# A change to a kernel

A Trainium2 kernel in Tile for eight cores. Each change is traced through the code before it is run; then its result is given, and at the end why.

## The inputs

From the reference program:

~~~python
D_MODEL = 1024
BATCH = 1
SEQ = 2048
DEPTH = 1
DEC_BATCH = 1
DEC_SEQ = 512
PAST_LEN = 128
HEAD_DIM = 64
A_HEADS = 8
A_WIDTH = A_HEADS * HEAD_DIM
B_HEADS = 4
B_QK_WIDTH = 2 * B_HEADS * HEAD_DIM
B_WIDTH = B_HEADS * 2 * HEAD_DIM
D_MIX = A_WIDTH + B_WIDTH
IN_SPLITS = (A_WIDTH, A_WIDTH, A_WIDTH, A_WIDTH, B_QK_WIDTH, B_QK_WIDTH, B_WIDTH, B_WIDTH)
D_IN_PROJ = A_WIDTH * 4 + B_QK_WIDTH * 2 + B_WIDTH * 2
DILATED_PATTERNS = ((128, 1), (512, 4), (2048, 16))
BAND_BLOCK = 64
DENSE_Q_BLOCK = 128
ROPE_THETA = 500000.0
ROPE_DIM = HEAD_DIM // 4
NORM_EPS = 1e-6
MASK_VALUE = -1e30
kernel_name = "hybrid_dilated_diff_encoder"
_drawn_inputs = setup_float32
def setup_float32(seed: int = 0) -> dict:
    key = jax.random.key(0)
    ks = jax.random.split(key, 16)
    f32 = jnp.float32
    return {
        "x_prompt": jax.random.normal(ks[0], (BATCH, SEQ, D_MODEL), f32),
        "x_sample": jax.random.normal(ks[1], (DEC_BATCH, DEC_SEQ, D_MODEL), f32),
        "c_prompt": jax.random.normal(ks[2], (BATCH, D_MODEL), f32),
        "c_sample": jax.random.normal(ks[3], (DEC_BATCH, D_MODEL), f32),
        "w_in": jax.random.normal(ks[4], (DEPTH, D_MODEL, D_IN_PROJ), f32) * D_MODEL ** -0.5,
        "w_out": jax.random.normal(ks[5], (DEPTH, D_MIX, D_MODEL), f32) * D_MIX ** -0.5,
        "g_pre": 1.0 + 0.02 * jax.random.normal(ks[6], (DEPTH, D_MODEL), f32),
        "g_post": 1.0 + 0.02 * jax.random.normal(ks[7], (DEPTH, D_MODEL), f32),
        "w_ada": jax.random.normal(ks[8], (DEPTH, D_MODEL, 3 * D_MODEL), f32) * (0.5 * D_MODEL ** -0.5),
        "b_ada": 0.01 * jax.random.normal(ks[9], (DEPTH, 3 * D_MODEL), f32),
        "lam_q1": 0.1 * jax.random.normal(ks[10], (DEPTH, HEAD_DIM), f32),
        "lam_k1": 0.1 * jax.random.normal(ks[11], (DEPTH, HEAD_DIM), f32),
        "lam_q2": 0.1 * jax.random.normal(ks[12], (DEPTH, HEAD_DIM), f32),
        "lam_k2": 0.1 * jax.random.normal(ks[13], (DEPTH, HEAD_DIM), f32),
        "g_sub": 1.0 + 0.02 * jax.random.normal(ks[14], (DEPTH, 2 * HEAD_DIM), f32),
    }
def setup_float32(seed=0):
    import zlib
    import numpy as np
    out = dict(_drawn_inputs(seed))
    spreads = {}
    factors = {'g_pre': 6.734,
     'g_post': 8.0,
     'b_ada': 3.918,
     'lam_q1': 8.0,
     'lam_q2': 3.569,
     'g_sub': 8.0}
    for name, (base, spread) in spreads.items():
        noise = np.random.default_rng([zlib.crc32(name.encode()), seed]).standard_normal(out[name].shape)
        drawn = base * np.exp(spread * noise) if base else spread * noise
        out[name] = __import__('jax').numpy.asarray(drawn.astype(out[name].dtype))
    for name, factor in factors.items():
        out[name] = (out[name] * factor).astype(out[name].dtype)
    return out
def setup_inputs():
    return {k: jnp.asarray(v).astype(jnp.bfloat16) for k, v in setup_float32(0).items()}
~~~

## The kernel

This version passes the check below. Parts that the changes do not touch are left out, as marked.

~~~python
import math
import numpy as np
import concourse.bass as bass
import concourse.tile as tile
from concourse import mybir
F32 = mybir.dt.float32
BF = mybir.dt.bfloat16
HF = mybir.dt.float16
ALU = mybir.AluOpType
ACT = mybir.ActivationFunctionType
AX = mybir.AxisListType
GROUP = [list(range(8))]
D = 1024
NT = 20
PO = 256
SO = 256 + 2048 + 256 + 64
PADDED = SO + 512 + 64
EPS = 1e-6
NEG = -1e30
SCALE = 0.125
def input_shard_spec():
    return {
        "w_ada": (None, None, ("core_a", "core_b", "hbm")),
        "b_ada": (None, ("core_a", "core_b", "hbm")),
    }
# ... lines 26 to 50 left out
    band = np.abs(c - n) <= 64
# ... lines 52 to 59 left out
PEN = {'vown': -1.0, 'mm': -0.31, 'tr': -0.63,
       'max': -0.39, 'dmax': 0.38, 'dfin': 0.11, 'gates': 0.38, 'exp': 0.35, 'av': 0.55,
       'dil': 0.53, 'fin0': 0.66, 'fin1': 0.64, 'fin2': -12.14, 'x': -14.79, 'late': 0.0, 'values': 0.0, 'max1': 0.28, 'max2': 0.56}
class Order:
    GAP = 0.12
    def __init__(self, **slots):
        self.free = dict.fromkeys(("PE", "A", "V", "P", "Y", "Q"), 0.0)
        self.ev, self.held = {}, {}
        self.slots = {k: [0.0] * n for k, n in slots.items()}
        self.threads, self.pending = [], []
    def add(self, gen, pen=0.0):
        self.threads.append([pen, gen, next(gen, None)])
# ... lines 72 to 86 left out
    def part(self, u, i, t):
# ... lines 88 to 102 left out
        for name, lat in u.get("sets", {}).items():
            self.ev[name] = max(self.ev.get(name, 0.0), t + lat)
    def run(self, until=None):
        while (self.threads or self.pending) and not (until and until()):
            best = None
# ... lines 108 to 132 left out
def kernel(tc, ins, outs):
    nc = tc.nc
    V, S, G, T, Y = nc.vector, nc.scalar, nc.gpsimd, nc.tensor, nc.sync
    lam_init = 0.8 - 0.6 * math.exp(0.0)
    import contextlib
    with contextlib.ExitStack() as st:
        P1 = st.enter_context(tc.tile_pool(name="const", bufs=1))
        W2 = st.enter_context(tc.tile_pool(name="work", bufs=2))
        PB = st.enter_context(tc.tile_pool(name="psb", bufs=2, space=bass.MemoryType.PSUM))
        PX = st.enter_context(tc.tile_pool(name="psx", bufs=2, space=bass.MemoryType.PSUM))
        PS = st.enter_context(tc.tile_pool(name="pss", bufs=2, space=bass.MemoryType.PSUM))
        early = contextlib.ExitStack()
        PE_ = early.enter_context(tc.tile_pool(name="early", bufs=1))
        WE = early.enter_context(tc.tile_pool(name="earlywork", bufs=2))
        DR = st.enter_context(tc.tile_pool(name="dr", bufs=1, space=bass.MemoryType.DRAM))
# ... lines 148 to 152 left out
        idf = P1.tile([128, 128], F32, name="idf")
        G.memset(idf[:], 0.0)
        G.affine_select(out=idf[:], in_=idf[:], compare_op=ALU.not_equal, fill=1.0, base=0,
                        pattern=[[-1, 128]], channel_multiplier=1)
        mhalf = P1.tile([128, 4], F32, name="mhalf")
        G.memset(mhalf[:], -0.5)
        crow = PE_.tile([16, 128], BF, name="crow")
        S.dma_start(crow[0:8, :], ins["c_prompt"][0].rearrange("(k p) -> k p", p=128))
        S.dma_start(crow[8:16, :], ins["c_sample"][0].rearrange("(k p) -> k p", p=128))
        wada = PE_.tile([128, 8, 384], BF, name="wada", tag="wh")
        Y.dma_start(wada[:], ins["w_ada"][0].rearrange("(k p) c -> p k c", p=128))
        xo = PE_.tile([128, 3, D], BF, name="xo", tag="xv")
        rows = (128, 128, 64)
        def xrow(c):
            return xp[0, bass.ds(pid * 64 + 512 * c, 64), :] if c < 4 else xs[0, bass.ds(pid * 64, 64), :]
# ... lines 168 to 170 left out
        bada = P1.tile([2, 384], BF, name="bada")
        Y.dma_start(bada[:], ins["b_ada"][0:1, :].to_broadcast([2, 384]))
        gpre = PE_.tile([8, 128], BF, name="gpre")
        Y.dma_start(gpre[:], ins["g_pre"][0].rearrange("(k p) -> k p", p=128))
# ... lines 175 to 177 left out
        wv = P1.tile([128, 8, D], BF, name="wv", tag="wgv")
        Y.dma_start(wv[:, :, 0:512], w_r[:, :, 1024:1536])
        gpost = P1.tile([128, D], BF, name="gpost", tag="gp")
        Y.dma_start(gpost[:], ins["g_post"][0:1, :].to_broadcast([128, D]))
        lamv = P1.tile([128, 4, 64], BF, name="lamv")
        gsT = P1.tile([128, 1], BF, name="gsT")
        gs8 = P1.tile([128, 1], F32, name="gs8")
        nlam = P1.tile([128, 1], F32, name="nlam")
        lt = P1.tile([128, 2, 64], F32, name="lt")
        l2 = P1.tile([128, 2], F32, name="l2")
        gd = DR.tile([48, 128], F32, name="gd")
        for j, n in enumerate(("lam_q1", "lam_k1", "lam_q2", "lam_k2")):
            Y.dma_start(lamv[:, j, :], ins[n][0:1, :].to_broadcast([128, 64]))
        Y.dma_start(gsT[:], ins["g_sub"][0].unsqueeze(1))
        modall = PE_.tile([48, 128], F32, name="modall")
        halla = PE_.tile([128, 8, 8, 128], HF, name="halla")
        hallb = PE_.tile([128, 8, 8, 192], HF, name="hallb")
        vrecv = P1.tile([128, 8, 3, 194], BF, name="vrecv")
        recv0 = P1.tile([128, 8, 192], HF, name="recv0")
        recv1 = P1.tile([128, 8, 192], HF, name="recv1")
        recv2 = P1.tile([64, 8, 192], HF, name="recv2")
# ... lines 199 to 201 left out
        block = contextlib.ExitStack()
        cc, sems = None, []
        def open_block(n, shared):
            nonlocal cc
            cc = block.enter_context(tc.collective(replica_groups=GROUP, sems=n, shared_outs=shared))
            sems[:] = list(cc.sems)
        open_block(6, [modall[:], hb_f, ha_f, vr_f, recv0[:]])
        def send(out_t, in_t, **pattern):
            rs, c = sems.pop(0), cc
            inc = c.remote_dma_broadcast_einops(out_t, in_t, remote_sem=rs, **pattern)
            return lambda: c.wait_inc(rs, inc, acquire=[out_t])
        idh = P1.tile([128, 128], HF, name="idh")
        V.tensor_copy(idh[:], idf[:])
        nidf = P1.tile([128, 128], HF, name="nidf")
        V.tensor_scalar(nidf[:], idf[:], -1.0, None, op0=ALU.mult)
        idb = P1.tile([128, 128], BF, name="idb")
        V.tensor_copy(idb[:], idf[:])
        cth = P1.tile([16, 128], F32, name="cth")
        S.activation(cth[:], crow[:], ACT.Tanh, scale=0.5)
        csil = P1.tile([16, 128], HF, name="csil")
        V.scalar_tensor_tensor(csil[:], cth[:], 1.0, crow[:], op0=ALU.add, op1=ALU.mult)
        ps = PS.tile([128, 16], HF, name="ps", tag="sm")
        T.transpose(ps[:], csil[:], idh[0:16, 0:16])
        cT = P1.tile([128, 16], HF, name="cT")
        V.tensor_copy(cT[:], ps[:])
        psm = PS.tile([2, 384], F32, name="psm", tag="sm")
        for k in range(8):
            T.matmul(psm[:], cT[:, k::8], wada[:, k, :], start=(k == 0), stop=(k == 7))
        mod = P1.tile([2, 384], F32, name="mod")
        xn = PE_.tile([128, 3, D], HF, name="xn")
        pts = {}
        def own_norm(j):
            r = rows[j]
            junk = W2.tile([128, D], BF, name="junk", tag="junk")
            ss = W2.tile([128, 1], F32, name="ss")
            S.activation(junk[0:r, :], xo[0:r, j, :], ACT.Square, accum_out=ss[0:r, :])
            V.tensor_scalar(ss[0:r, :], ss[0:r, :], 1.0 / D, EPS, op0=ALU.mult, op1=ALU.add)
            G.tensor_tensor(ss[0:r, :], ss[0:r, :], mhalf[0:r, 0:1], op=ALU.pow)
            V.tensor_scalar(xn[0:r, j, :], xo[0:r, j, :], ss[0:r, :], None, op0=ALU.mult)
            pt = PX.tile([128, 8, 128], HF, name="pt", tag="ex") if j == 1 else PB.tile([128, 8, 128], HF, name="pt", tag="big")
            pts[j] = pt
            for k in range(8):
                T.transpose(pt[:, k, 0:r], xn[0:r, j, 128 * k:128 * k + 128], idh[0:r, 0:r])
        own_norm(0)
        V.scalar_tensor_tensor(mod[:], psm[:], 0.5, bada[:], op0=ALU.mult, op1=ALU.add)
        send(modall[:], mod[:], repeat="R s (b f) -> S (R s b) f", sizes=dict(b=3))()
        psg = PS.tile([128, 8], BF, name="psg", tag="sm")
        T.transpose(psg[:], gpre[:], idb[0:8, 0:8])
        own_norm(2)
        own_norm(1)
        gpT = P1.tile([128, 8], F32, name="gpT")
        V.tensor_copy(gpT[:], psg[:])
        V.tensor_copy(wv[0:1, 0, 512:513], mod[0:1, 0:1])
        Y.dma_start(wv[:, :, 512:1024], w_r[:, :, 3072:3584])
        psa = PS.tile([128, 48], F32, name="psa", tag="sm")
        T.transpose(psa[:], modall[:], idf[0:48, 0:48])
        modT = P1.tile([128, 2, 24], F32, name="modT")
        V.tensor_copy(modT[:].rearrange("p s (r b) -> p r s b", b=3), psa[:].rearrange("p (r s b) -> p r s b", r=8, s=2))
        sc = P1.tile([128, 2, 8], F32, name="sc")
        V.scalar_tensor_tensor(sc[:], modT[:, :, 8:16], 1.0, gpT[:].unsqueeze(1).to_broadcast([128, 2, 8]),
                               op0=ALU.add, op1=ALU.mult)
        hTa = P1.tile([128, 8, 128], HF, name="hTa", tag="ha")
        hTb = P1.tile([128, 8, 192], HF, name="hTb", tag="hb")
        dst = {0: (hTb, 0, 0), 1: (hTa, 0, 0), 2: (hTb, 128, 1)}
        def own_h(j):
            r = rows[j]
            ht, off, sq = dst[j]
            for k in range(8):
                if j == 2:
                    S.activation(ht[:, k, off:off + r], pts[j][:, k, 0:r], ACT.Identity,
                                 bias=modT[:, sq, k:k + 1], scale=sc[:, sq, k:k + 1])
                else:
                    V.tensor_scalar(ht[:, k, off:off + r], pts[j][:, k, 0:r], sc[:, sq, k:k + 1],
                                    modT[:, sq, k:k + 1], op0=ALU.mult, op1=ALU.add)
        own_h(0)
        wq = PE_.tile([128, 8, 256], BF, name="wq")
# ... lines 278 to 281 left out
        rt = PE_.tile([128, NT, 32], F32, name="rt")
        Y.dma_start(rt[:], rt_d[:, :, :])
        mk_d = nc.inline_tensor(_masks(), name="dil_masks")
        mk = P1.tile([128, 1152], BF, name="mk")
        Y.dma_start(mk[:], mk_d[:, :])
        mW, mF, mH, cH = mk[:, 0:256], mk[:, 256:384], mk[:, 384:512], mk[:, 512:640]
        mK = mk[:, 640:1152]
        vsend = PE_.tile([128, 8, 3, 194], BF, name="vsend", tag="xv")
        G.memset(vsend[64:128, :, 2, :], 0.0)
# ... lines 291 to 295 left out
        got_a = send(ha_f, hTa[:].rearrange("p k t -> p (k t)"), repeat="R p f -> S p R f")
        V.tensor_scalar(gs8[:], gsT[:], 0.5 * (1.0 - lam_init), None, op0=ALU.mult)
        V.tensor_tensor(lt[:], lamv[:, 0::2, :], lamv[:, 1::2, :], op=ALU.mult)
        V.tensor_reduce(l2[:], lt[:], axis=AX.X, op=ALU.add)
        S.activation(l2[:], l2[:], ACT.Exp)
        V.tensor_tensor(nlam[:], l2[:, 1:2], l2[:, 0:1], op=ALU.subtract)
        V.tensor_scalar(nlam[:], nlam[:], -lam_init, None, op0=ALU.add)
        Y.dma_start(gd[:, :], modall[:])
        lowQA = P1.tile([128, 2560], HF, name="lowQA")
        lowKA = P1.tile([128, PADDED], HF, name="lowKA")
        upQA = P1.tile([128, 2560], HF, name="upQA")
        upKA = P1.tile([128, PADDED], HF, name="upKA")
        lowQB = P1.tile([128, 2560], HF, name="lowQB")
        lowKB = P1.tile([128, 2560], HF, name="lowKB")
        upQB = P1.tile([128, 2560], HF, name="upQB")
        upKB = P1.tile([128, 2560], HF, name="upKB")
        zer = P1.tile([128, 5, 65], BF, name="zer")
# ... lines 313 to 320 left out
        vd = DR.tile([PADDED, 65], BF, name="vd")
# ... lines 322 to 325 left out
        vsd = DR.tile([512, 129], BF, name="vsd")
        vBs = P1.tile([128, 4, 129], BF, name="vBs")
        got_b()
        got_a()
        od = Order(big=2, ex=2, sm=2, PT=2, qk=3, pe=6, fin=2, tt=1)
        od.free.update(PE=15.0, A=17.0, V=18.5, P=30.0, Y=19.0, Q=36.0)
        od.ev.update(hTb=17.2, hTa=18.5, wv0=11.0, wv1=17.5, hallb=27.0, halla=36.0, wq=27.0, zero=0.0)
        def unit(emit, st, **kw):
            if not isinstance(emit, list):
                emit, st = [emit], [st]
            return dict(emit=emit, st=st, **kw)
        def th_vown():
            for j in (0, 2, 1):
                for n in range(2):
                    def emit(j=j, n=n):
                        r = rows[j]
                        ht, off, sq = dst[j]
                        pv = PB.tile([128, 512], F32, name="pv", tag="big")
                        for k in range(8):
                            T.matmul(pv[0:r], ht[:, k, off:off + r], wv[:, k, 512 * n:512 * n + 512],
                                     start=(k == 0), stop=(k == 7))
                        if n == 0:
                            S.copy(vsend[0:r, :, j, 0:64], pv[0:r].rearrange("p (h e) -> p h e", h=8))
                        else:
                            vb = pv[0:r].rearrange("p (h e) -> p h e", h=4)
                            V.tensor_copy(vsend[0:r, 0::2, j, 65:193], vb)
                            S.copy(vsend[0:r, 1::2, j, 65:193], vb)
                    yield unit(emit, [("PE", 2.1), ("A", .5)] if n == 0 else [("PE", 2.1), ("V", .6), ("A", .5)],
                               deps=["hTa" if j == 1 else "hTb", "wv%d" % n], slot="big",
                               sets={"vown": 0.0} if (j, n) == (1, 1) else {})
            def emit():
                send(vr_f, vsend[:].rearrange("p r t f -> p r (t f)"), rearrange="R P S F -> S P R F")()
            yield unit(emit, [("P", .1), ("Q", 3.3)], deps=["vown"], sets={"vrecv": 2.0})
        hS = PE_.tile([128, 8, 512], HF, name="hS", tag="wh")
        def th_hs():
            def emit():
                for k in range(0, 8, 2):
                    V.tensor_copy(hS[:, k:k + 2, :].rearrange("p k (r t) -> p k r t", r=8),
                                  hallb[:, :, k:k + 2, 128:192].rearrange("p r k t -> p k r t"))
            yield unit(emit, [("V", 1.4)], deps=["hallb"], sets={"hS": 0.0})
        qks = {}
        def th_mm():
            for g in (4, 0, 1, 2, 3):
                for h in range(2):
                    def emit(g=g, h=h):
                        if h == 0:
                            qks[g] = WE.tile([128, 4, 256], HF, name="qk", bufs=3)
                        pp = PX.tile([128, 2, 256], F32, name="pp", tag="ex")
                        for v in range(2):
                            u = 2 * h + v
                            for k in range(8):
                                hh = hS[:, k, 128 * u:128 * u + 128] if g == 4 else \
                                    (hallb if g < 2 else halla)[:, (4 * g + u) % 8, k, 0:128]
                                T.matmul(pp[:, v, :], hh, wq[:, k, :], start=(k == 0), stop=(k == 7))
                        S.copy(qks[g][:, 2 * h:2 * h + 2, :], pp[:])
# ... lines 381 to 383 left out
        def th_tr():
            for g in (4, 0, 1, 2, 3):
                def rope(g=g):
                    t0 = 4 * g
                    x = qks[g][:].rearrange("p t (h e) -> p t h e", h=4)
                    t1 = WE.tile([128, 4, 4, 16], F32, name="t1")
                    t2 = WE.tile([128, 4, 4, 16], F32, name="t2")
                    cs = rt[:, t0:t0 + 4, :].unsqueeze(2)
                    G.tensor_tensor(t1[:], x[:, :, :, 0:16], cs[:, :, :, 0:16].to_broadcast([128, 4, 4, 16]), op=ALU.mult)
                    G.tensor_tensor(t2[:, :, :, 0:8], x[:, :, :, 8:16], cs[:, :, :, 16:24].to_broadcast([128, 4, 4, 8]), op=ALU.mult)
                    G.tensor_tensor(t2[:, :, :, 8:16], x[:, :, :, 0:8], cs[:, :, :, 24:32].to_broadcast([128, 4, 4, 8]), op=ALU.mult)
                    G.tensor_tensor(x[:, :, :, 0:16], t1[:], t2[:], op=ALU.add)
                yield unit(rope, [("P", 2.3)], deps=["mm%d" % g], sets={"rope%d" % g: 0.0})
                def trans(a, g=g):
                    def tokview(tl, off, rows_):
                        if g == 4:
                            return tl[rows_, off + (0 if off else 2048):][:, 0:512]
                        w = tl[rows_, off:off + 2048].rearrange("p (c r i) -> p c r i", c=4, r=8)
                        return w[:, 2 * (g // 2):2 * (g // 2) + 2, 4 * (g % 2):4 * (g % 2) + 4, :]
# ... lines 403 to 405 left out
                    tp = PS.tile([128, 4, 128], HF, name="tp", tag="sm")
                    for u in range(4):
                        T.transpose(tp[:, u, :], qks[g][:, u, 128 * a:128 * a + 128], idh[:])
                    def src(rows_, plain):
                        if g == 4 or plain:
                            return tp[rows_].rearrange("p a b -> p (a b)")
                        return tp[rows_].rearrange("p r (h i) -> p h r i", h=2)
# ... lines 413 to 430 left out
        def th_values():
            def emit():
                for t in range(2):
                    for h in range(2):
                        c = PO + 1024 * t + 512 * h
                        Y.dma_start(vd[c:c + 512, :].rearrange("(r i) d -> i r d", i=64),
                                    vrecv[64 * h:64 * h + 64, :, t, 0:65])
                Y.dma_start(vd[SO:SO + 512, :].rearrange("(r i) d -> i r d", i=64), vrecv[0:64, :, 2, 0:65])
                Y.dma_start(vsd[:, :].rearrange("(r i) d -> i r d", i=64), vrecv[0:64, :, 2, 65:194])
            yield unit(emit, [("Y", 3.5)], deps=["vrecv", "tr3"], sets={"vd": 2.0})
        wg = P1.tile([128, 8, D], BF, name="wg", tag="wgv")
        GT = P1.tile([128, 8, 320], BF, name="GT")
        wo_box = []
        def th_gates():
            def emit():
                S.dma_start(wg[:, :, 0:512], w_r[:, :, 1536:2048])
                S.dma_start(wg[:, :, 512:1024], w_r[:, :, 3584:4096])
            yield unit(emit, [("A", 1.2), ("Q", 6.3)], deps=["vown"], sets={"wg": 2.0})
            for f in range(8):
                x = {}
                def emit(f=f, x=x):
                    pg = PS.tile([128, 320], F32, name="pg", tag="sm")
                    for k in range(8):
                        T.matmul(pg[:, 0:128], wg[:, k, 128 * f:128 * f + 128], hTa[:, k, :], start=(k == 0), stop=(k == 7))
                    for k in range(8):
                        T.matmul(pg[:, 128:320], wg[:, k, 128 * f:128 * f + 128], hTb[:, k, :], start=(k == 0), stop=(k == 7))
                    x["pg"] = pg
                def emit2(f=f, x=x):
                    pg = x["pg"]
                    th = W2.tile([128, 320], F32, name="th")
                    S.activation(th[:], pg[:], ACT.Tanh, scale=0.5)
                    xg = W2.tile([128, 320], BF, name="xg")
                    S.activation(xg[:], pg[:], ACT.Copy, scale=gs8[:] if f >= 4 else 0.5)
                    G.tensor_scalar(th[:], th[:], 1.0, None, op0=ALU.add)
                    G.tensor_tensor(GT[:, f, :], th[:], xg[:], op=ALU.mult)
                yield unit([emit, emit2], [[("PE", 1.4)], [("A", .75), ("P", 1.7)]], deps=["wg"], slot="sm",
                           sets={"G": 0.0} if f == 7 else {})
            def emit():
                wo = P1.tile([128, 8, D], BF, name="wo", tag="wgv")
                wo_box.append(wo)
                Y.dma_start(wo[:], ins["w_out"][0].rearrange("(k p) c -> p k c", p=128))
            yield unit(emit, [("Y", .6), ("Q", 6.3)], deps=["G"], sets={"wo": 2.0})
        def cols(base, start, n, step):
            a = base + start
            return slice(a, a + (n - 1) * step + 1, step)
# ... lines 476 to 488 left out
        QO = (0, 2048)
        KO = (PO, SO)
        def qsel(tl, seq, kind, d):
            b = d.get("b", 0)
            return tl[:, cols(QO[seq], d["r"] + 128 * b * d["dil"], 128, d["dil"])]
        def ksel(tl, seq, kind, d, start, n):
            return tl[:, cols(KO[seq], d["r"] + start * d["dil"], n, d["dil"])]
        mAs = [P1.tile([128, 48], HF, name="mA0"), P1.tile([128, 8], HF, name="mA1")]
        def span(kind, d):
            lo, hi = 0, 256 if kind == "W" else 128
            if kind == "W":
                lo = 64 if d["b"] == 0 else 0
                hi = 192 if d["b"] == d["L"] - 1 else 256
            return lo, hi
        def dil_max_group(seq, kind, grp, x):
            w = 256 if kind == "W" else 128
            x["pm"] = pm = PB.tile([128, 2, 512], F32, name="pm", tag="big")
            for i, d in enumerate(grp):
                lo, hi = span(kind, d)
                start = 128 * d["b"] - 64 if kind == "W" else 0
                half, o = i % 2, (i // 2) * w
                q, k = (upQA[64:128], upKA[64:128]) if half else (lowQA[0:64], lowKA[0:64])
                T.matmul(pm[:, half, o + lo:o + hi], qsel(q, seq, kind, d),
                         ksel(k, seq, kind, d, start + lo, hi - lo), start=True, stop=True)
        def dil_max_red(seq, kind, grp, x):
            w = 256 if kind == "W" else 128
            m, pm = mAs[seq], x["pm"]
            mask = {"W": mW, "F": mF, "H": mH}[kind]
            for i, d in enumerate(grp):
                lo, hi = span(kind, d)
                half, o = i % 2, (i // 2) * w
                jk = W2.tile([128, 256], BF, name="jk")
                V.tensor_tensor_reduce(out=jk[:, lo:hi], in0=pm[:, half, o + lo:o + hi], in1=mask[:, lo:hi],
                                       scale=1.0, scalar=-3e38, op0=ALU.add, op1=ALU.max,
                                       accum_out=m[:, d["mi"]:d["mi"] + 1])
        def dil_units(seq, groups, deps):
            for gi, (kind, grp) in enumerate(groups):
                x = {}
                yield unit([lambda kind=kind, grp=grp, x=x: dil_max_group(seq, kind, grp, x),
                            lambda kind=kind, grp=grp, x=x: dil_max_red(seq, kind, grp, x)],
                           [[("PE", .42)], [("V", 1.4 if kind == "W" else .95)]], deps=deps, slot="big", sets={"dm%d_%d" % (seq, gi): 0.0})
        def dil_fin(seq):
# ... lines 531 to 533 left out
            def one():
                x["pr"] = pr = PB.tile([n, 2, 512], F32, name="pr", tag="big")
# ... lines 536 to 539 left out
                if seq == 0:
                    x["p2"] = p2 = PS.tile([n, 512], F32, name="pr2", tag="sm")
                    for i in range(32):
                        T.matmul(p2[:, 16 * i:16 * i + 16], nidf[:, i::32], m[:, 32:48], start=True, stop=True)
                with tc.high_priority():
                    if seq == 0:
                        mm1 = P1.tile([n, 512], F32, name="mm1")
                        V.tensor_copy(mm1[:], pr[:, 0, :])
                        V.tensor_tensor(mm1[:], mm1[:], pr[:, 1, :], op=ALU.min)
                        mh = P1.tile([n, 512], HF, name="mh")
# ... lines 550 to 559 left out
        ngs = [P1.tile([128, 4], HF, name="ng%d" % a) for a in range(5)]
        mxs = [P1.tile([128, 4, 2], F32, name="mx%d" % a) for a in range(4)]
        def max_units(a, hh):
            c0 = 512 * a
            for u in range(0, 4, 2 if a == 4 else 1):
                x = {}
                def emit2(u=u, x=x):
                    pm = x["pm"]
                    if a == 4:
                        V.tensor_reduce(ngs[a][:, u:u + 2], pm[:], axis=AX.X, op=ALU.max, negate=True)
                    else:
                        V.tensor_reduce(mxs[a][:, u, hh:hh + 1], pm[:].rearrange("p a b -> p (a b)"), axis=AX.X, op=ALU.max)
                def emit(u=u, x=x):
                    q = slice(c0 + 128 * u, c0 + 128 * u + 128)
                    pm = PB.tile([128, 2, 512], F32, name="pm", tag="big")
                    x["pm"] = pm
                    if a == 4:
                        q2 = slice(c0 + 128 * u + 128, c0 + 128 * u + 256)
                        T.matmul(pm[:, 0, :], lowQB[0:64, q], lowKB[0:64, 2048:2560], start=True, stop=True)
                        T.matmul(pm[:, 1, :], upQB[64:128, q2], upKB[64:128, 2048:2560], start=True, stop=True)
                    else:
                        k = 1024 * hh
                        T.matmul(pm[:, 0, :], lowQB[0:64, q], lowKB[0:64, k:k + 512], start=True, stop=True)
                        T.matmul(pm[:, 1, :], upQB[64:128, q], upKB[64:128, k + 512:k + 1024], start=True, stop=True)
                deps = ["B4"] if a == 4 else ["B%d" % g for g in range(2 * max(hh, a // 2) + 2)]
                yield unit([emit, emit2], [[("PE", .42)], [("V", 1.13)]], deps=deps, slot="big", sets={"mx%d%d%d" % (a, hh, u): 0.0})
        def max_fin(a):
            c0 = 512 * a
            x = {}
            def emit():
                if a < 4:
                    V.tensor_reduce(ngs[a][:], mxs[a][:], axis=AX.X, op=ALU.max, negate=True)
            yield unit(emit, [("V", .1)], sets={"ng%d" % a: 0.0},
                       deps=["mx%d0%d" % (a, u) for u in (0, 2)] if a == 4 else ["mx%d%d%d" % (a, h, u) for h in range(2) for u in range(4)])
            def emit():
                pr = PS.tile([1, 512], HF, name="prb", tag="sm")
                for u in range(4):
                    T.transpose(pr[:, 128 * u:128 * u + 128], ngs[a][:, u:u + 1], idh[:])
                x["pr"] = pr
            def emit2():
                S.copy(lowQB[64:65, c0:c0 + 512], x["pr"][:])
            yield unit([emit, emit2], [[("PE", .3)], [("A", .48)]], deps=["ng%d" % a], slot="sm", sets={"mrowB%d" % a: 0.0})
        def th_max():
            yield from max_units(4, 0)
            yield from max_units(0, 0)
            yield from max_fin(4)
            yield from max_units(0, 1)
            yield from max_fin(0)
        def th_max_more(*chunks):
            for a in chunks:
                yield from max_units(a, 0)
                yield from max_units(a, 1)
                yield from max_fin(a)
        def th_dmax():
            g0, g1 = qtiles(0), qtiles(1)
            yield from dil_units(1, g1, ["A4"])
            yield from dil_units(0, g0, ["A0", "A1", "A2", "A3"])
        def th_dil_fin(seq, dep):
            for u in dil_fin(seq):
                u.setdefault("deps", []).extend(dep)
                yield u
# ... lines 621 to 634 left out
        PL = st.enter_context(tc.tile_pool(name="late", bufs=1, reuse_waits="tile"))
        WF = st.enter_context(tc.tile_pool(name="fin", bufs=1, reuse_waits="tile"))
        WE3 = st.enter_context(tc.tile_pool(name="pework", bufs=6, reuse_waits="tile"))
        WO = st.enter_context(tc.tile_pool(name="owork", bufs=2, reuse_waits="tile"))
        WL = st.enter_context(tc.tile_pool(name="latework", bufs=2, reuse_waits="tile"))
        vd1 = PL.tile([128, 17, 65], BF, name="vd1")
        vd4 = PL.tile([128, 5, 4, 65], BF, name="vd4")
        vd16 = PL.tile([128, 16, 65], BF, name="vd16")
        vs1 = PL.tile([128, 5, 65], BF, name="vs1")
        vs4 = PL.tile([128, 4, 65], BF, name="vs4")
        gg = PL.tile([128, 2, 1152], F32, name="gg")
        xr = PL.tile([128, 3, D], BF, name="xr")
        def th_late():
            def emit():
                Y.dma_start(vd1[:], vd[PO - 64:PO - 64 + 17 * 128, :].rearrange("(c p) d -> p c d", p=128))
                Y.dma_start(vd4[:].rearrange("p c r d -> p c (r d)"),
                            vd[0:2560, :].rearrange("(c i r) d -> i c (r d)", c=5, r=4))
                Y.dma_start(vd16[:].rearrange("p r d -> p (r d)"), vd[PO:PO + 2048, :].rearrange("(j r) d -> j (r d)", r=16))
                Y.dma_start(vs1[:], vd[SO - 64:SO - 64 + 5 * 128, :].rearrange("(c p) d -> p c d", p=128))
                Y.dma_start(vs4[:].rearrange("p r d -> p (r d)"), vd[SO:SO + 512, :].rearrange("(j r) d -> j (r d)", r=4))
                Y.dma_start(vBs[:], vsd[:, :].rearrange("(c p) d -> p c d", p=128))
            yield unit(emit, [("Y", 3.0)], deps=["vd"], sets={"vlate": 4.0, "vBs": 4.0})
            def emit():
                for i, (r, sq) in enumerate(((slice(0, 128), 0), (slice(0, 64), 0), (slice(64, 128), 1))):
                    n = r.stop - r.start
                    s = min(i, 1)
                    g3 = gd[:, :].rearrange("(r s b) f -> s r (b f)", s=2, b=3)[sq, 5:8, :]
                    Y.dma_start(gg[r, s, :].rearrange("p (r x) -> p r x", r=3), g3.unsqueeze(0).to_broadcast([n, 3, 384]))
                for j, p, c in ((0, 0, 0), (0, 64, 1), (1, 0, 2), (1, 64, 4), (2, 0, 3)):
                    Y.dma_start(xr[p:p + 64, j, :], xrow(c))
            yield unit(emit, [("Y", 5.0), ("Q", 5.5)], deps=["mrowA0", "wo"], sets={"ggl": 2.0})
            def emit():
                for s in range(2):
                    G.tensor_tensor(gg[:, s, 128:], gg[:, s, 128:], gpost[:], op=ALU.mult)
            yield unit(emit, [("P", 4.1)], deps=["ggl"], sets={"gg": 0.0})
        send4 = PL.tile([64, 8, 192], HF, name="send4")
        sends = [tl[0:64, 0:1536].rearrange("p (r f) -> p r f", r=8) for tl in (upQA, upKA, upQB, upKB)] + [send4[:]]
        recvs = [recv0[0:64], recv0[64:128], recv1[0:64], recv2[:], recv1[64:128]]
        def scores(blocks, mask):
            pm = PX.tile([128, 512], F32, name="px", tag="ex")
            pe = WE3.tile([128, 512], BF, name="pe")
            T.matmul(pm[:], idb[:], mask, start=True, stop=False, skip_group_check=True)
            for k, q, o, n in blocks:
                T.matmul(pm[:, o:o + n], k, q, start=False, stop=True, skip_group_check=True)
            return pm, pe
        AFTER = {0: [], 1: ['E40'], 4: ['E10'], 2: ['E40'], 3: []}
        def th_dil(order):
            for a in order:
                seq = 1 if a == 4 else 0
                q0 = 512 * a
                jobs = []
                pieces = []
                for dil in (1, 4):
                    if seq and dil == 4:
                        break
                    for i in range(4):
                        if i % 2 == 0:
                            bl, jb = [], []
                        b, r = (4 * a + i, 0) if dil == 1 else (a, i)
                        if seq:
                            b, r = i, 0
                        qs = lowQA[:, cols(q0, 128 * i if dil == 1 else i, 128, dil)]
                        for u in range(2):
                            o = 256 * (i % 2) + 128 * u
                            s0 = 128 * b - 64 + 128 * u
                            bl.append((lowKA[:, cols(KO[seq], r + s0 * dil, 128, dil)], qs, o, 128))
                            vt = vs1[:, b + u, :] if seq else (vd1[:, b + u, :] if dil == 1 else vd4[:, b + u, r, :])
                            oc = slice(128 * i, 128 * i + 128) if dil == 1 else slice(i, 512, 4)
                            jb.append((vt, o, 128, oc))
                        if i % 2:
                            pieces.append((bl, mK, jb, False))
                bl, jb = [], []
                for r in range(4 if seq else 16):
                    if seq:
                        bl.append((lowKA[:, cols(KO[1], r, 128, 4)], lowQA[:, cols(q0, r, 128, 4)], 128 * r, 128))
                        jb.append((vs4[:, r, :], 128 * r, 128, slice(r, 512, 4)))
                    else:
                        bl.append((lowKA[:, cols(KO[0], r, 128, 16)], lowQA[:, cols(q0, r, 32, 16)], 32 * r, 32))
                        jb.append((vd16[:, r, :], 32 * r, 32, slice(r, 512, 16)))
                mask = mH.unsqueeze(1).to_broadcast([128, 4, 128]) if seq else \
                    mF[:, 32 * a:32 * a + 32].unsqueeze(1).to_broadcast([128, 16, 32])
                pieces.append((bl, mask, jb, seq == 1))
                for i, (bl, mask, jb, count) in enumerate(pieces):
                    x = {}
                    def emit(bl=bl, mask=mask, x=x):
                        x["s"] = scores(bl, mask)
                    def emit2(jb=jb, count=count, x=x, jobs=jobs):
                        pm, pe = x["s"]
                        S.activation(pe[:], pm[:], ACT.Exp, scale=SCALE)
                        if count:
                            pv = pe[:].rearrange("p (a n) -> p a n", n=128)
                            V.tensor_tensor(pv, pv, cH.unsqueeze(1).to_broadcast([128, 4, 128]), op=ALU.mult)
                        jobs.extend((pe,) + j for j in jb)
                    yield unit([emit, emit2], [[("PE", .56)], [("A", .48)] + ([("V", .35)] if count else [])], slot="ex",
                               hold=[("pe", "pe%d_%d" % (a, i))], deps=["mrowA%d" % seq] + AFTER[a], sets={"P%d_%d" % (a, i): 0.0})
                box = {}
                def emit():
                    po = PS.tile([65, 512], F32, name="po", tag="sm")
                    for i, (p, vt, o, n, oc) in enumerate(jobs):
                        T.matmul(po[:, oc], vt, p[:, o:o + n], start=(i == 0), stop=(i == len(jobs) - 1), skip_group_check=True)
                    box["po"] = po
                def emit2(box=box):
                    box["ob"] = PL.tile([65, 512], F32, name="ob")
                    S.copy(box["ob"][:], box["po"][:])
                yield unit([emit, emit2], [[("PE", 1.4)], [("A", .5)]], slot="sm", deps=["vlate"] + ["P%d_%d" % (a, i) for i in range(len(pieces))],
                           drop=["pe%d_%d" % (a, i) for i in range(len(pieces))], sets={"ob%d" % a: 0.0})
                def emit():
                    pt = PS.tile([128, 4, 65], F32, name="pot", tag="sm")
                    for u in range(4):
                        T.transpose(pt[:, u, :], box["ob"][:, 128 * u:128 * u + 128], idf[0:65, 0:65])
                    box["pt"] = pt
                def emit2(a=a, box=box):
                    pt = box["pt"]
                    rc = W2.tile([128, 4, 1], F32, name="rc4")
                    V.reciprocal(rc[:], pt[:, :, 64:65])
                    for h in range(2):
                        r = slice(64 * h, 64 * h + 64)
                        V.tensor_tensor(sends[a][:, h::2, 0:64], pt[r, :, 0:64], rc[r].to_broadcast([64, 4, 64]), op=ALU.mult)
                yield unit([emit, emit2], [[("PE", .3)], [("V", .8)]], slot="sm", deps=["ob%d" % a], sets={"D%d" % a: 0.0})
        pts_ = {}
        def th_exp(order):
            for a in order:
# ... lines 757 to 759 left out
                for e in range(2):
                    for kk in range(0, nk, 2):
                        x = {}
                        def emit2(a=a, e=e, kk=kk, x=x):
                            S.activation(pts_[a, e][:, kk:kk + 2, :], x["pm"][:], ACT.Exp, scale=SCALE)
                        def emit(e=e, kk=kk, x=x):
                            if kk == 0:
                                pts_[a, e] = WL.tile([128, 16, 256], BF, name="PT")
                            pm = x["pm"] = PX.tile([128, 2, 256], F32, name="px", tag="ex")
                            for u in range(2):
                                T.matmul(pm[:, u, :], lowKB[:, k0 + 128 * (kk + u):k0 + 128 * (kk + u) + 128],
                                         lowQB[:, c0 + 256 * e:c0 + 256 * e + 256], start=True, stop=True)
                        yield unit([emit, emit2], [[("PE", .27)], [("A", .48)]], slot="ex", deps=["mrowB%d" % a],
                                   hold=[("PT", "PT%d%d" % (a, e))] if kk == 0 else [],
                                   sets={"E%d%d" % (a, e): 0.0} if kk == nk - 2 else {})
        def th_av(order):
            for a in order:
                seq = 1 if a == 4 else 0
                nk = 4 if seq else 16
                for e in range(2):
                    for v in range(2):
                        x = {}
                        def emit2(a=a, e=e, v=v, x=x):
                            u, po = 2 * e + v, x["po"]
                            rc = W2.tile([128, 1], F32, name="rc")
                            V.reciprocal(rc[:], po[:, 128:129])
                            V.tensor_scalar(sends[a][:, 2 * u, 64:192], po[0:64, 0:128], rc[0:64, :], None, op0=ALU.mult)
                            V.tensor_scalar(sends[a][:, 2 * u + 1, 64:192], po[64:128, 0:128], rc[64:128, :], None, op0=ALU.mult)
                        def emit(e=e, v=v, x=x):
                            po = x["po"] = PS.tile([128, 129], F32, name="pob", tag="sm")
                            for kk in range(nk):
                                vt = vBs[:, kk, :] if seq else vrecv[:, kk % 8, kk // 8, 65:194]
                                T.matmul(po[:], pts_[a, e][:, kk, 128 * v:128 * v + 128], vt,
                                         start=(kk == 0), stop=(kk == nk - 1))
                        yield unit([emit, emit2], [[("PE", .068 * nk)], [("V", .85)]], slot="sm",
                                   deps=["E%d%d" % (a, e), "vBs" if seq else "vrecv"], drop=["PT%d%d" % (a, e)] if v else [], early={"AVP%d" % a: 0.0} if e and v else {},
                                   sets={"AV%d" % a: 0.0} if e and v else {})
        ogs = []
        def th_x(order):
            for i, a in enumerate(order):
                def emit(i=i, a=a):
                    if i == 2:
                        block.close()
                        ogs.extend(WO.tile([128, 8, D], BF, name="o%d" % j, tag="o") for j in range(2))
                        open_block(5, [recv1[:], recv2[:], ogs[0][:], ogs[1][:]])
                    send(recvs[a], sends[a], rearrange="R P S F -> S P R F")()
                yield unit(emit, [("P", .35), ("Q", .6)], deps=["AV%d" % a, "D%d" % a], sets={"recv%d" % a: 1.9, "x%d" % i: -2.0})
        GCOL = ((128, 192), (0, 256), (64,))
        def th_fin(j, deps):
            r = 64 if j == 2 else 128
            def once(name, tag, shape, dt):
                return P1.tile(shape, dt, name=name + "1", tag=tag) if j == 1 else WF.tile(shape, dt, name=name)
            rv = (recv0, recv1, recv2)[j]
            x = {}
            def p0():
                x["y"] = y = once("y", "ha", [128, D], BF)
                G.tensor_copy(y[0:r, 0:512].rearrange("p (h e) -> p h e", h=8), rv[0:r, :, 0:64])
                x["dd"] = dd = once("dd", "gp", [128, 4, 128], F32)
                V.scalar_tensor_tensor(dd[0:r], rv[0:r, 1::2, 64:192], nlam[0:r], rv[0:r, 0::2, 64:192],
                                       op0=ALU.mult, op1=ALU.add)
                x["sv"] = W2.tile([128, 4], F32, name="sv")
                jk = W2.tile([128, 256], BF, name="jk")
                for h in range(4):
                    V.tensor_tensor_reduce(out=jk[0:r, 0:128], in0=dd[0:r, h, :], in1=dd[0:r, h, :], scale=1.0 / 128, scalar=EPS,
                                           op0=ALU.mult, op1=ALU.add, accum_out=x["sv"][0:r, h:h + 1])
            def p3():
                G.tensor_tensor(x["sv"][0:r], x["sv"][0:r], mhalf[0:r], op=ALU.pow)
            def p4():
                V.tensor_tensor(x["y"][0:r, 512:1024].rearrange("p (h e) -> p h e", h=4), x["dd"][0:r],
                                x["sv"][0:r].unsqueeze(2).to_broadcast([r, 4, 128]), op=ALU.mult)
            yield unit([p0, p3, p4], [[("V", 1.5)], [("P", 1.0)], [("V", .63)]],
                       deps=deps + (["gg", "G"] if j == 1 else []), hold=[("fin", "fin%d" % j)], sets={"fy%d" % j: 0.0})
            def warm(n):
                pw = PX.tile([128, 512], F32, name="pw", tag="ex")
                for _ in range(n):
                    T.matmul(pw[:], idb[:], mk[:, 0:512], start=True, stop=True)
            if j == 2:
                yield unit(lambda: warm(22), [("PE", 5.2)], slot="ex", deps=["AVP3"], sets={"warm": 0.0})
            def emit():
                x["yT"] = once("yT", "hb", [128, 8, 128], BF)
                x["pt"] = pt = PS.tile([128, 8, 128], BF, name="pty", tag="sm")
                for k in range(8):
                    T.transpose(pt[:, k, 0:r], x["y"][0:r, 128 * k:128 * k + 128], idb[0:r, 0:r])
            def emit2():
                for i, c in enumerate(GCOL[j]):
                    V.tensor_tensor(x["yT"][:, :, 64 * i:64 * i + 64], x["pt"][:, :, 64 * i:64 * i + 64], GT[:, :, c:c + 64], op=ALU.mult)
# ... lines 846 to 849 left out
            def r01():
                ss = x["ss"]
                V.tensor_scalar(ss[0:r, 0:1], ss[0:r, 0:1], ss[0:r, 1:2], EPS, op0=ALU.add, op1=ALU.add)
                G.tensor_tensor(ss[0:r, 0:1], ss[0:r, 0:1], mhalf[0:r, 0:1], op=ALU.pow)
            for n in range(2):
                def q0(n=n):
                    if n == 0:
                        x["ss"] = W2.tile([128, 2], F32, name="ss2")
                        x["junk"] = W2.tile([128, D], BF, name="junk", tag="junk")
                        x["tt"] = WF.tile([128, 2, 512], F32, name="tt", tag="big32")
                    if j == 2:
                        x["pg"][n] = PX.tile([128, 512], F32, name="pgx", tag="ex")[0:r]
                    elif n == 0:
                        pg = PB.tile([128, 2, 512], F32, name="pgo", tag="big")
# ... lines 864 to 867 left out
                def q1(n=n):
                    S.activation(x["junk"][0:r, 512 * n:512 * n + 512], x["pg"][n], ACT.Square, scale=1.0 / 32,
                                 accum_out=x["ss"][0:r, n:n + 1])
                def q2(n=n):
                    V.tensor_tensor(x["tt"][0:r, n, :], x["pg"][n], gg[0:r, min(j, 1), 128 + 512 * n:640 + 512 * n], op=ALU.mult)
# ... lines 873 to 879 left out
            def r2():
                x["ot"] = WF.tile([128, D], BF, name="ot", bufs=2)
                if j == 2:
                    for n in range(2):
                        w = slice(512 * n, 512 * n + 512)
                        V.scalar_tensor_tensor(x["ot"][0:r, w], x["tt"][0:r, n, :], x["ss"][0:r, 0:1],
                                               xr[0:r, j, w], op0=ALU.mult, op1=ALU.add)
                    return
                V.scalar_tensor_tensor(x["ot"][0:r], x["tt"][0:r].rearrange("p a b -> p (a b)"), x["ss"][0:r, 0:1],
                                       xr[0:r, j, :], op0=ALU.mult, op1=ALU.add)
            yield unit(r2, [("V", 1.2)], drop=["fin%d" % j, "tt%d" % j],
                       deps=["fq%d0" % j, "fq%d1" % j], sets={"fo%d" % j: 0.0})
            def emit():
                o0, ot = outs[0][0], x["ot"]
                if j == 2:
                    block.close()
                    o2 = WO.tile([64, 2, 8, 512], BF, name="o2", tag="o")
                    open_block(2, [o2[:, n] for n in range(2)])
                    got = [send(o2[:, n], ot[0:r, 512 * n:512 * n + 512], repeat="R p f -> S p R f") for n in range(2)]
                    for n in range(2):
                        got[n]()
                        Y.dma_start(o0[1536:2048, 512 * n:512 * n + 512].rearrange("(r i) d -> i r d", r=8), o2[:, n])
                    return
                o = ogs[j]
                send(o[:], ot[:], repeat="R p f -> S p R f")()
                for h, d in enumerate((0, 512) if j == 0 else (1024, None)):
                    dst_ = outs[1][0] if d is None else o0[d:d + 512, :]
                    Y.dma_start(dst_.rearrange("(r i) d -> i r d", r=8), o[64 * h:64 * h + 64])
# ... lines 908 to 921 left out
~~~

## The check

Each version is built for the chip and then run in the instruction-level simulator with its race detector on. The run must end, and the outputs must be finite and agree with the reference within bounds. A version can fail by a data race, a semaphore race, a deadlock, NaN or inf, wrong values, a read of memory that it has not written, or a refusal by the build. The simulator fills memory that was never written with NaN and refuses most reads of bytes that still belong to an earlier tile. Tile gives a tile its slot at its first write; tiles of one tag take their slots in the order in which the code first writes them, while other ready work may be reordered; a deadlock over slots is found when the kernel is built.

## Change 1, to the kernel above

~~~diff
--- before.py
+++ after.py
@@ -247,6 +247,11 @@
         send(modall[:], mod[:], repeat="R s (b f) -> S (R s b) f", sizes=dict(b=3))()
         psg = PS.tile([128, 8], BF, name="psg", tag="sm")
         T.transpose(psg[:], gpre[:], idb[0:8, 0:8])
+        pw0 = PX.tile([128, 384], F32, name="pw0", tag="ex")
+        def warm0(n):
+            for _ in range(n):
+                T.matmul(pw0[:], idb[:], wada[:, 0, :], start=True, stop=True)
+        warm0(2)
         own_norm(2)
         own_norm(1)
         gpT = P1.tile([128, 8], F32, name="gpT")
@@ -255,6 +260,7 @@
         Y.dma_start(wv[:, :, 512:1024], w_r[:, :, 3072:3584])
         psa = PS.tile([128, 48], F32, name="psa", tag="sm")
         T.transpose(psa[:], modall[:], idf[0:48, 0:48])
+        warm0(9)
         modT = P1.tile([128, 2, 24], F32, name="modT")
         V.tensor_copy(modT[:].rearrange("p s (r b) -> p r s b", b=3), psa[:].rearrange("p (r s b) -> p r s b", r=8, s=2))
         sc = P1.tile([128, 2, 8], F32, name="sc")
@@ -673,9 +679,10 @@
         def scores(blocks, mask):
             pm = PX.tile([128, 512], F32, name="px", tag="ex")
             pe = WE3.tile([128, 512], BF, name="pe")
-            T.matmul(pm[:], idb[:], mask, start=True, stop=False, skip_group_check=True)
+            if mask is not None:
+                T.matmul(pm[:], idb[:], mask, start=True, stop=False, skip_group_check=True)
             for k, q, o, n in blocks:
-                T.matmul(pm[:, o:o + n], k, q, start=False, stop=True, skip_group_check=True)
+                T.matmul(pm[:, o:o + n], k, q, start=mask is None, stop=True, skip_group_check=True)
             return pm, pe
         AFTER = {0: [], 1: ['E40'], 4: ['E10'], 2: ['E40'], 3: []}
         def th_dil(order):
@@ -702,7 +709,7 @@
                             oc = slice(128 * i, 128 * i + 128) if dil == 1 else slice(i, 512, 4)
                             jb.append((vt, o, 128, oc))
                         if i % 2:
-                            pieces.append((bl, mK, jb, False))
+                            pieces.append((bl, None, jb, False))
                 bl, jb = [], []
                 for r in range(4 if seq else 16):
                     if seq:
@@ -711,21 +718,34 @@
                     else:
                         bl.append((lowKA[:, cols(KO[0], r, 128, 16)], lowQA[:, cols(q0, r, 32, 16)], 32 * r, 32))
                         jb.append((vd16[:, r, :], 32 * r, 32, slice(r, 512, 16)))
-                mask = mH.unsqueeze(1).to_broadcast([128, 4, 128]) if seq else \
-                    mF[:, 32 * a:32 * a + 32].unsqueeze(1).to_broadcast([128, 16, 32])
-                pieces.append((bl, mask, jb, seq == 1))
+                pieces.append((bl, mH.unsqueeze(1).to_broadcast([128, 4, 128]) if seq else None, jb, seq == 1))
+                last = len(pieces) - 1
+                def band(pe, i):
+                    if i < last:
+                        pv = pe[:].rearrange("p (i u c) -> p i u c", u=2, c=128)
+                        for u in range(2):
+                            sg = 1 if u == 0 else -1
+                            G.affine_select(out=pv[:, :, u, :], in_=pv[:, :, u, :], compare_op=ALU.is_ge, fill=0.0, base=0,
+                                            pattern=[[0, 2], [-sg, 128]], channel_multiplier=sg)
+                    else:
+                        pv = pe[:].rearrange("p (r c) -> p r c", c=32)
+                        for sg in (1, -1):
+                            G.affine_select(out=pv, in_=pv, compare_op=ALU.is_ge, fill=0.0, base=64 - sg * 32 * a,
+                                            pattern=[[0, 16], [-sg, 32]], channel_multiplier=sg)
                 for i, (bl, mask, jb, count) in enumerate(pieces):
                     x = {}
                     def emit(bl=bl, mask=mask, x=x):
                         x["s"] = scores(bl, mask)
-                    def emit2(jb=jb, count=count, x=x, jobs=jobs):
+                    def emit2(jb=jb, count=count, x=x, jobs=jobs, i=i, mask=mask, band=band):
                         pm, pe = x["s"]
                         S.activation(pe[:], pm[:], ACT.Exp, scale=SCALE)
+                        if mask is None:
+                            band(pe, i)
                         if count:
                             pv = pe[:].rearrange("p (a n) -> p a n", n=128)
                             V.tensor_tensor(pv, pv, cH.unsqueeze(1).to_broadcast([128, 4, 128]), op=ALU.mult)
                         jobs.extend((pe,) + j for j in jb)
-                    yield unit([emit, emit2], [[("PE", .56)], [("A", .48)] + ([("V", .35)] if count else [])], slot="ex",
+                    yield unit([emit, emit2], [[("PE", .3 if mask is None else .56)], [("A", .48), ("V", .35) if count else ("P", 1.3)]], slot="ex",
                                hold=[("pe", "pe%d_%d" % (a, i))], deps=["mrowA%d" % seq] + AFTER[a], sets={"P%d_%d" % (a, i): 0.0})
                 box = {}
                 def emit():
~~~

### Trace

1. The hunks, in order.
   - Hunk 1: new PSUM tile `pw0` [128,384] F32 (tag "ex", pool `PX`), function `warm0`, and `warm0(2)` ahead of `own_norm(2)`.
   - Hunk 2: `warm0(9)` after the `psa` transpose.
   - Hunk 3: `scores` accepts `mask=None`. The mask matmul is then skipped and every block matmul gets `start=True`.
   - Hunk 4: the dilation 1 and 4 pieces carry `None` in place of `mK`.
   - Hunk 5: the last piece carries `None` for the prompt and keeps `mH` for a=4. `band` zeroes parts of `pe` on GpSimd after Exp, and unit stages change from A (or A,V) to A,P (or A,V).

2. Space for `pw0`. It takes 384·4 = 1536 bytes, so one bank. `PB` uses 2 slots of 4 KiB, `PX` 2 of 2 KiB and `PS` 2 of 2 KiB, which is 4+2+2 = 8 banks. The tag's maximum stays at 2 KiB, because `pp` is 2·256·4 = 2048 bytes. Nothing grows.

3. Slot order in "ex". First writes run `pw0` (slot 0, `warm0(2)`), then `pt` of `own_norm(1)` (slot 1), then the first `pp` in `th_mm`. `pw0` is last touched by `warm0(9)`, which needs only `idb` and `wada`. `pt` is last read by `own_h(1)`. Neither waits for a `pp`, so no slot cycle arises here.

4. Operands of the warm matmuls. `idb` is written by `V.tensor_copy(idb[:], idf[:])` and `wada` by its DMA, both earlier. Both are BF, lhsT is [128,128] and rhs [128,384], so the output is [128,384]. `hS` shares tag "wh" with `wada`, and its first write is traced after `warm0(9)`, so Tile makes it wait. `pw0` is never read, so repeated starts harm nothing.

5. Does `start=True` on several blocks of one bank lose data? In a band piece o is 0, 128, 256, 384, each with n=128. In the last prompt piece o = 32r for r=0..15, each with n=32. Both cover 512 columns exactly once. The Trainium skill's PSUM page says a first matmul clears the written bits of the bank, not the data. No later matmul accumulates on an earlier column, so each block keeps its own product. For a=4's last piece `mask is None` is False, and the old mask-then-accumulate path remains.

6. Do the selects match the removed masks? For u=0, s0 = 128b-64, so key row p sits at offset p-64 against query c. The condition |p-64-c| ≤ 64 over p,c in 0..127 reduces to p ≥ c. With sg=1 the value is p-c ≥ 0, as required. For u=1 the offset is p+64, which gives p ≤ c, and sg=-1 yields c-p ≥ 0. The view `(i u c)` has u at stride 128, matching `o = 256*(i%2)+128*u`.

   For the last piece the query is 32a+c. sg=1 gives 64-32a+p-c ≥ 0 and sg=-1 gives 64+32a-p+c ≥ 0. At a=0 this keeps p ≤ 64+c, and at a=3 it keeps p ≥ 32+c. Together they are |p-(32a+c)| ≤ 64, the rule in the visible line `band = np.abs(c - n) <= 64`. The rest of `_masks` is left out, but this geometry is the window that `dil_max_red` uses.

7. Is `band` bound to the right `a` and `last`? `i`, `mask` and `band` are defaults, while `a` and `last` are generator variables. They change only after the generator passes the `po` and `pot` units. `po` depends on every "P%d_%d", and those names are set by units whose stages include `emit2`. Parts of `Order` are left out. On the printed deps, all `emit2` calls for one a precede its `po`, so the binding is right.

8. Legality and order of the selects. `pe` is SBUF bf16, so GpSimd may touch it. The views have dims [2,128] and [16,32], matching the patterns. The earlier `idf` line uses the same instruction with fill applied where the test fails. The order ACT write, Pool rewrite, PE read is tracked by Tile on `pe`. The two selects per piece either touch disjoint u halves or rewrite the same partitions per core.

9. What does Exp now see? Before, an out-of-band score received the large negative mask before Exp, giving 0. Now `S.activation(pe[:], pm[:], ACT.Exp, scale=SCALE)` runs on the raw score, and the zeroing comes afterwards. The subtracted row maximum comes from `dil_max_red`, which adds `mask` before the max, so it bounds in-band scores only. Can an out-of-band score exceed it by more than about 88.7, where fp32 and bf16 exp become inf?

10. Size of the scores. `g_pre` is near 1 times 6.734, and `xn` has unit rms. `w_in` has variance 1/1024. The factor 1+scale adds about a tenth of variance, so q and k have a standard deviation near 7. No normalisation of q or k is visible in `th_mm` or `rope`, and rope preserves size. A product over 64 dims has standard deviation 49·8 ≈ 392, and times 0.125 that is about 49. An excess of 88.7 is therefore only 1.8 standard deviations above the in-band maximum.

11. How often? Each prompt query has about 360 distinct in-band keys, whose maximum averages near 2.95 sd with visible spread. Its blocks also hold about 127+127+32 out-of-band entries. Averaged over that spread, the chance that one entry exceeds the maximum by 1.8 sd is about 2e-6. There are 2048·286 ≈ 590,000 entries per head and 8 heads, so about 4.7 million entries, and around ten are expected to overflow. Rows with a weak in-band maximum are the likely sites. This is an estimate from the printed draws, but it makes an inf in some `pe` likely.

12. Does the inf reach the output? The select replaces, by its form, the out-of-band element with fill 0.0. If it acts as a true select the inf vanishes before the `po` matmul. If it were a product, 0·inf would give NaN. The Trainium skill does not say which. Either way the ACT instruction itself writes inf on the way, where the old mask kept every value finite.

13. Remaining place: a=4. Its dil=1 pieces also use `None` with the same selects, and there `dm1` covers in-band keys only, so the same exposure exists at 512 queries. Its last piece keeps `mH`, and `cH` multiplies finite values.

14. Weighing. Warm matmuls, banks, slots, band geometry and closures all close. The one fault found is that Exp is unbounded on out-of-band scores, which the input scale makes overflow to inf in a handful of entries before `affine_select` removes them. If only final outputs mattered and the select is clean, the version would pass. The forecast is an inf met on the way, held with moderate confidence.

Verdict before the run: it produces NaN or inf (chance of passing: 42 in 100).

### Result

The version produced NaN or inf.

~~~text
concourse.bass_interp.WorkerFailure: Worker process crashed during simulation: 1 (exit code 1), 3 (exit code 1), 4 (exit code 1), 5 (exit code 1), 6 (exit code 1), 7 (exit code 1), 8 (exit code 1)
Worker 1 raised bass_rust.NonfiniteError: dt.float32@px_1563_set:[[512, 128], [1, 512]]_acted has 1 nonfinite elements, 0.00152587890625%
(The other workers' errors are in this exception's `raised`, and on stderr.)
~~~

## Trying a fix

Steps 9 to 11 found it. Worker 1's message counts 1 nonfinite in the activated `px_1563_set`, and 1/65536 is its 0.0015 percent of [128,512]. A repair must bound raw scores before Exp; one clamp also covers step 13's a=4 pieces.

~~~diff
--- before.py
+++ after.py
@@ -739,4 +739,6 @@
                     def emit2(jb=jb, count=count, x=x, jobs=jobs, i=i, mask=mask, band=band):
                         pm, pe = x["s"]
+                        if mask is None:
+                            V.tensor_scalar(pm[:], pm[:], 640.0, None, op0=ALU.min)
                         S.activation(pe[:], pm[:], ACT.Exp, scale=SCALE)
                         if mask is None:
@@ -746,5 +748,5 @@
                             V.tensor_tensor(pv, pv, cH.unsqueeze(1).to_broadcast([128, 4, 128]), op=ALU.mult)
                         jobs.extend((pe,) + j for j in jb)
-                    yield unit([emit, emit2], [[("PE", .3 if mask is None else .56)], [("A", .48), ("V", .35) if count else ("P", 1.3)]], slot="ex",
+                    yield unit([emit, emit2], [[("PE", .3 if mask is None else .56)], [("V", .66), ("A", .48), ("P", 1.3)] if mask is None else [("A", .48), ("V", .35)]], slot="ex",
                                hold=[("pe", "pe%d_%d" % (a, i))], deps=["mrowA%d" % seq] + AFTER[a], sets={"P%d_%d" % (a, i): 0.0})
                 box = {}
~~~

With scores capped at 640, Exp sees at most 640·0.125 = 80, about 5.5e34, finite in fp32 and bf16. In-band scores sit near or below zero after the row maximum, so they do not change, and `affine_select` then zeroes the rest. VectorE rewrites `pm` in place, so no space is added and Tile orders matmul, clamp and Exp. The remaining risks are the changed issue order from `Order` and a hidden fault in the selects; a pass is likely. Chance of passing: 83 in 100.

The patched version passed the check.

The patched version passed, in the simulator only; it was not run on a chip. The patch cures the fault: every piece with `mask=None` is bounded before Exp, a=4's included. It leaves the mask matmuls out and keeps the selects and the warm matmuls; in exchange VectorE runs a clamp that Exp waits for. The forecast that in-band scores sit near or below zero rests on left-out lines of `dil_fin`. No hunk was tested alone.

## Why change 1 failed

The deciding rule, from the message, is that a nonfinite activation result stops the run, whatever later overwrites it. Before the change, `mK` and `mF` entered `pm` ahead of Exp, so the exponentials of out-of-band scores underflowed to 0.

On a chip, by the code's `fill=0.0`, the inf would be overwritten before the `po` matmul reads `pe`, provided `affine_select` replaces elements rather than multiplying them (not run), so only the checker objects.

The trace in hindsight. The forecast was right. Step 9 decided it, by setting the maximum over masked scores against an Exp on raw ones, and step 10 gave the size: 88.7 / 49 = 1.8.

Step 11 is false at "about 360 distinct in-band keys". The bands hold 129 + 129 + about 97 = 355 before overlaps, and the first two alone share 33 offsets, so the distinct number is below 325. Some of its 286 out-of-band entries are also in-band at another dilation and hence bounded.

Its "around ten" was an estimate; seven workers crashed, and only worker 1's message is printed. Step 9 leans on `dil_fin`, partly left out, for the subtraction. The failing run settles that overflow occurs. The patched version passed with the selects kept, which bears out step 6's geometry on finite values; step 12's doubt about a select that meets an inf stays open.

To carry over. When masking moves from before an Exp to after it, check whether the subtracted maximum covers the entries no longer masked, and size their excess from the input scales against about 88.7, because this checker stops at the activation's own inf.
